# A change to a kernel

A Trainium2 kernel in raw Bass for eight cores. Each change is traced through the code before it is run; then its result is given, and at the end why.

## The reference

~~~python
import jax, jax.numpy as jnp
from jax import lax
import numpy as np
D_MODEL = 1024
BATCH = 32
SEQ = 256
DEPTH = 1
DEC_BATCH = 8
DEC_SEQ = 4096
PAST_LEN = 512
GRID_W = 64
D_RNN = 1024
RNN_HEADS = 16
RNN_HEAD_DIM = D_RNN // RNN_HEADS
CONV_W = 4
CONV_LEFT = 2
LRU_C = 8.0
D_GMLP = 1024
GMLP_GROUPS = 8
GMLP_GROUP_DIM = D_GMLP // GMLP_GROUPS
CHUNK = 128
D_FF = 2816
N_MOD = 9
EPS = 1e-6
IN_COLS = 2 * D_RNN + 2 * D_GMLP + 2 * D_MODEL
IN_SPLITS = (D_RNN, 2 * D_RNN, 2 * D_RNN + D_GMLP, 2 * D_RNN + 2 * D_GMLP,
             2 * D_RNN + 2 * D_GMLP + D_MODEL)
kernel_name = "hybrid_rglru_gmlp_diffusion_step"
def rms_norm(x, g):
    xf = x.astype(jnp.float32)
    y = xf * lax.rsqrt(jnp.mean(xf * xf, axis=-1, keepdims=True) + EPS)
    return (y * g.astype(jnp.float32)).astype(x.dtype)
def modulate(x, g, shift, scale):
    return rms_norm(x, g) * (1 + scale) + shift
def grid_pos_embed(n_tokens, dtype):
    rows = n_tokens // GRID_W
    t = jnp.arange(rows * GRID_W)
    r = (t // GRID_W).astype(jnp.float32)
    col = (t % GRID_W).astype(jnp.float32)
    q = D_MODEL // 4
    freqs = 1.0 / (10000.0 ** (jnp.arange(q, dtype=jnp.float32) / q))
    ang_r = r[:, None] * freqs
    ang_c = col[:, None] * freqs
    pe = jnp.concatenate([jnp.sin(ang_r), jnp.cos(ang_r), jnp.sin(ang_c), jnp.cos(ang_c)], axis=-1)
    return pe.astype(dtype)
def swiglu(x, w_gate, w_up, w_down):
    return (jax.nn.silu(x @ w_gate) * (x @ w_up)) @ w_down
def centred_dwconv(x, w, b):
    T = x.shape[1]
    xp = jnp.pad(x, ((0, 0), (CONV_LEFT, CONV_W - 1 - CONV_LEFT), (0, 0)))
    out = xp[:, 0:T] * w[0]
    for k in range(1, CONV_W):
        out = out + xp[:, k:k + T] * w[k]
    return out + b
def _lru_combine(lhs, rhs):
    a1, b1 = lhs
    a2, b2 = rhs
    return a1 * a2, a2 * b1 + b2
def rg_lru(x, h0, w_r, b_r, w_i, b_i, lam, reverse):
    B, T, _ = x.shape
    xh = x.reshape(B, T, RNN_HEADS, RNN_HEAD_DIM)
    r = jax.nn.sigmoid(jnp.einsum('bthi,hij->bthj', xh, w_r).reshape(B, T, D_RNN) + b_r)
    i = jax.nn.sigmoid(jnp.einsum('bthi,hij->bthj', xh, w_i).reshape(B, T, D_RNN) + b_i)
    log_a = (LRU_C * r.astype(jnp.float32)) * jax.nn.log_sigmoid(lam.astype(jnp.float32))
    a = jnp.exp(log_a)
    mult = jnp.sqrt(jnp.maximum(-jnp.expm1(2.0 * log_a), 0.0))
    bx = mult * (i * x).astype(jnp.float32)
    a_cum, b_cum = lax.associative_scan(_lru_combine, (a, bx), reverse=reverse, axis=1)
    h = a_cum * h0[:, None].astype(jnp.float32) + b_cum
    return h.astype(x.dtype)
def chunk_gmlp(u, v, g_v, w_s, b_s):
    B, T, _ = v.shape
    n = T // CHUNK
    vn = rms_norm(v, g_v).reshape(B, n, CHUNK, GMLP_GROUPS, GMLP_GROUP_DIM)
    mixed = jnp.einsum('gpq,bnqgc->bnpgc', w_s, vn) + b_s.T[None, None, :, :, None]
    return u * mixed.reshape(B, T, D_GMLP)
def mixer(h, h0_f, h0_b, p):
    z = h @ p['w_in']
    xr, gr, u, v, ga, gb = jnp.split(z, IN_SPLITS, axis=-1)
    xr = centred_dwconv(xr, p['conv_w'], p['conv_b'])
    hf = rg_lru(xr, h0_f, p['w_r'][0], p['b_r'][0], p['w_i'][0], p['b_i'][0], p['lam'][0], False)
    hb = rg_lru(xr, h0_b, p['w_r'][1], p['b_r'][1], p['w_i'][1], p['b_i'][1], p['lam'][1], True)
    y_rnn = jax.nn.gelu(gr) * (hf + hb)
    y_g = chunk_gmlp(jax.nn.gelu(u), jax.nn.gelu(v), p['gmlp_norm'], p['w_s'], p['b_s'])
    merged = jax.nn.sigmoid(ga) * (y_rnn @ p['w_br']) + jax.nn.sigmoid(gb) * (y_g @ p['w_bg'])
    return merged @ p['w_out'], hf[:, -1], hb[:, 0]
def trunk_layer(x, cond, h0_f, h0_b, p):
    m = (jax.nn.silu(cond) @ p['w_mod'] + p['b_mod']).reshape(cond.shape[0], N_MOD, 1, D_MODEL)
    sh1, sc1, g1 = m[:, 0], m[:, 1], m[:, 2]
    sh2, sc2, g2 = m[:, 3], m[:, 4], m[:, 5]
    sh3, sc3, g3 = m[:, 6], m[:, 7], m[:, 8]
    x = x + 0.5 * g1 * swiglu(modulate(x, p['norm1'], sh1, sc1), p['ff1_gate'], p['ff1_up'], p['ff1_down'])
    y, hf, hb = mixer(modulate(x, p['norm2'], sh2, sc2), h0_f, h0_b, p)
    x = x + g2 * y
    x = x + 0.5 * g3 * swiglu(modulate(x, p['norm3'], sh3, sc3), p['ff2_gate'], p['ff2_up'], p['ff2_down'])
    return x, hf, hb
def setup_inputs(seed: int = 0) -> dict:
    key = jax.random.key(seed)
    ks = jax.random.split(key, 40)
    nrm = lambda k, shape, s: jax.random.normal(k, shape, jnp.float32) * s
    gain = lambda k, shape: 1.0 + 0.02 * jax.random.normal(k, shape, jnp.float32)
    L = DEPTH
    a0 = jax.random.uniform(ks[18], (L, 2, D_RNN), jnp.float32, 0.9, 0.999)
    return {
        "x_prompt": nrm(ks[0], (BATCH, SEQ, D_MODEL), 1.0),
        "x_sample": nrm(ks[1], (DEC_BATCH, DEC_SEQ, D_MODEL), 1.0),
        "state_rnn_fwd": nrm(ks[2], (DEC_BATCH, DEPTH, D_RNN), 1.0),
        "state_rnn_bwd": nrm(ks[3], (DEC_BATCH, DEPTH, D_RNN), 1.0),
        "c": nrm(ks[4], (DEC_BATCH, D_MODEL), 1.0),
        "c_ctx": nrm(ks[5], (D_MODEL,), 1.0),
        "w_mod": nrm(ks[6], (L, D_MODEL, N_MOD * D_MODEL), D_MODEL ** -0.5),
        "b_mod": nrm(ks[7], (L, N_MOD * D_MODEL), 0.02),
        "norm1": gain(ks[8], (L, D_MODEL)),
        "norm2": gain(ks[9], (L, D_MODEL)),
        "norm3": gain(ks[10], (L, D_MODEL)),
        "ff1_gate": nrm(ks[11], (L, D_MODEL, D_FF), D_MODEL ** -0.5),
        "ff1_up": nrm(ks[12], (L, D_MODEL, D_FF), D_MODEL ** -0.5),
        "ff1_down": nrm(ks[13], (L, D_FF, D_MODEL), D_FF ** -0.5),
        "w_in": nrm(ks[14], (L, D_MODEL, IN_COLS), D_MODEL ** -0.5),
        "conv_w": nrm(ks[15], (L, CONV_W, D_RNN), CONV_W ** -0.5),
        "conv_b": nrm(ks[16], (L, D_RNN), 0.02),
        "w_r": nrm(ks[17], (L, 2, RNN_HEADS, RNN_HEAD_DIM, RNN_HEAD_DIM), RNN_HEAD_DIM ** -0.5),
        "b_r": nrm(ks[19], (L, 2, D_RNN), 0.02),
        "w_i": nrm(ks[20], (L, 2, RNN_HEADS, RNN_HEAD_DIM, RNN_HEAD_DIM), RNN_HEAD_DIM ** -0.5),
        "b_i": nrm(ks[21], (L, 2, D_RNN), 0.02),
        "lam": jnp.log(a0 / (1.0 - a0)),
        "gmlp_norm": gain(ks[22], (L, D_GMLP)),
        "w_s": nrm(ks[23], (L, GMLP_GROUPS, CHUNK, CHUNK), CHUNK ** -0.5),
        "b_s": gain(ks[24], (L, GMLP_GROUPS, CHUNK)),
        "w_br": nrm(ks[25], (L, D_RNN, D_MODEL), D_RNN ** -0.5),
        "w_bg": nrm(ks[26], (L, D_GMLP, D_MODEL), D_GMLP ** -0.5),
        "w_out": nrm(ks[27], (L, D_MODEL, D_MODEL), D_MODEL ** -0.5),
        "ff2_gate": nrm(ks[28], (L, D_MODEL, D_FF), D_MODEL ** -0.5),
        "ff2_up": nrm(ks[29], (L, D_MODEL, D_FF), D_MODEL ** -0.5),
        "ff2_down": nrm(ks[30], (L, D_FF, D_MODEL), D_FF ** -0.5),
        "norm_f": gain(ks[31], (D_MODEL,)),
    }
def reference(x_prompt, x_sample, state_rnn_fwd, state_rnn_bwd, c, c_ctx,
              w_mod, b_mod, norm1, norm2, norm3, ff1_gate, ff1_up, ff1_down,
              w_in, conv_w, conv_b, w_r, b_r, w_i, b_i, lam, gmlp_norm, w_s, b_s,
              w_br, w_bg, w_out, ff2_gate, ff2_up, ff2_down, norm_f):
    def layer_params(l):
        return dict(w_mod=w_mod[l], b_mod=b_mod[l], norm1=norm1[l], norm2=norm2[l], norm3=norm3[l],
                    ff1_gate=ff1_gate[l], ff1_up=ff1_up[l], ff1_down=ff1_down[l],
                    w_in=w_in[l], conv_w=conv_w[l], conv_b=conv_b[l],
                    w_r=w_r[l], b_r=b_r[l], w_i=w_i[l], b_i=b_i[l], lam=lam[l],
                    gmlp_norm=gmlp_norm[l], w_s=w_s[l], b_s=b_s[l],
                    w_br=w_br[l], w_bg=w_bg[l], w_out=w_out[l],
                    ff2_gate=ff2_gate[l], ff2_up=ff2_up[l], ff2_down=ff2_down[l])
    xc = x_prompt
    zeros = jnp.zeros((x_prompt.shape[0], D_RNN), x_prompt.dtype)
    st_f, st_b = [], []
    for l in range(DEPTH):
        xc, hf, hb = trunk_layer(xc, c_ctx[None], zeros, zeros, layer_params(l))
        st_f.append(hf)
        st_b.append(hb)
    y_prompt = rms_norm(xc, norm_f)
    new_state_rnn_fwd = jnp.stack(st_f, axis=1)
    new_state_rnn_bwd = jnp.stack(st_b, axis=1)
    xs = x_sample + grid_pos_embed(x_sample.shape[1], x_sample.dtype)[None]
    for l in range(DEPTH):
        xs, _, _ = trunk_layer(xs, c, state_rnn_fwd[:, l], state_rnn_bwd[:, l], layer_params(l))
    y_sample = rms_norm(xs, norm_f)
    return (y_prompt, y_sample, new_state_rnn_fwd, new_state_rnn_bwd)
~~~

## The kernel

This version passes the check below. Parts that the changes do not touch are left out, as marked.

~~~python
import contextlib
import math
import numpy as np
import concourse.bass as bass
import concourse.mybir as mybir
from concourse.bass_utils import run_bass_kernel_spmd
F32 = mybir.dt.float32
BF16 = mybir.dt.bfloat16
I32 = mybir.dt.int32
AF = mybir.ActivationFunctionType
ALU = mybir.AluOpType
D = 1024
DFF = 2816
NJ = DFF // 128
NT = 10
# ... lines 16 to 35 left out
class Prog:
    ENG = ("pe", "act", "dve", "pool", "sp")
# ... lines 38 to 42 left out
    def add(self, eng, emit, reads=(), writes=(), dma=False, dur=0.1, tbl=None, cost=0.0, vbs=()):
# ... lines 44 to 59 left out
        for k in reads:
# ... lines 61 to 63 left out
            r.append(i)
# ... lines 65 to 69 left out
        self.ops.append(dict(eng=eng, emit=emit, dma=dma, deps=deps, dur=dur, tbl=tbl, cost=cost, vbs=vbs, t=self.now, i=i))
    def schedule(self, nbanks, lat, dma_lat, switch, bias):
# ... lines 72 to 75 left out
        for i, op in enumerate(ops):
            left[i] = len(op["deps"])
            for d in op["deps"]:
                succ[d].append(i)
# ... lines 80 to 84 left out
        for i in range(n):
            if left[i] == 0:
                ready[ops[i]["eng"]].append(i)
# ... lines 88 to 92 left out
        while len(order) < n:
# ... lines 94 to 109 left out
            t0, e = best
            pick = None
            for i in ready[e]:
                op = ops[i]
                if max(free[e], rt[i]) > t0:
                    continue
                if e == "pe":
                    o = len(opens(op))
                    if o and (len(banks) < o or sorted(banks)[o - 1][0] > t0):
# ... lines 119 to 140 left out
            end = t0 + dur
            free[e] = end
            if op["dma"]:
                st = max(end, dma_free)
                dma_free = st + op["cost"]
                end = dma_free + dma_lat
            for v in op["vbs"]:
                v.left -= 1
                v.users.append(i)
                if v.left == 0:
                    banks.append((end + lat, v.b, v))
            order.append(i)
            op["sim"] = (t0, end)
            for j in succ[i]:
# ... lines 155 to 157 left out
                if left[j] == 0:
                    ready[ops[j]["eng"]].append(j)
# ... lines 160 to 162 left out
        for i in order:
            op = ops[i]
            op["deps"] = {newpos[d] for d in op["deps"]}
            out.append(op)
        self.ops = out
        self.end = max(free.values())
    def build(self, nc, stack, dma_ring):
# ... lines 170 to 172 left out
        for i, op in enumerate(ops):
            if op["dma"]:
# ... lines 175 to 180 left out
                dma_ops[e].append(i)
# ... lines 182 to 185 left out
        for i, op in enumerate(ops):
# ... lines 187 to 189 left out
            for d in sorted(op["deps"], reverse=True):
# ... lines 191 to 201 left out
                waits.append(d)
# ... lines 203 to 260 left out
        def _(e):
            run("sp", e)
def build_nc():
# ... lines 264 to 271 left out
    xin = din("xin", [NT, 128, 4096])
# ... lines 273 to 277 left out
    yout = dout("yout", [NT, 128, 4096])
# ... lines 279 to 288 left out
    HFS = dscr("HFS", [8, 128, 5120], F32)
# ... lines 290 to 292 left out
    with contextlib.ExitStack() as top:
        INFO = {}
        cur = [16640]
        def al(name, shape, dt, at=None):
# ... lines 297 to 305 left out
        def keys(ap):
            if isinstance(ap, Lazy):
                return [("vb", ap.vb.i)]
            st = ap.ap
            row = st[0][0]
            lo = hi = ap.offset % row
            for step, n in st[1:]:
# ... lines 313 to 377 left out
        def cp(eng, out, in_):
            P.add(eng, lambda e: e.tensor_copy(out=out, in_=in_), ks(in_), ks(out), dur=0.12 + 0.0005 * cols(out))
        def memset(eng, ap, val):
            P.add(eng, lambda e: e.memset(ap, val), (), ks(ap), dur=0.1 + 0.0005 * cols(ap))
        ISSUE = {"sp": 0.08, "act": 0.08, "pool": 0.9}
# ... lines 383 to 388 left out
        def ld(eng, out, in_, r=(), cast=False):
            P.add(eng, lambda e: e.dma_start(out=out, in_=in_), list(r), ks(out), dma=True, dur=ISSUE[eng],
                  cost=dcost(out, 2.6 if cast else 1.0))
        def st(eng, out, in_, w=()):
            P.add(eng, lambda e: e.dma_start(out=out, in_=in_), ks(in_), list(w), dma=True, dur=ISSUE[eng], cost=dcost(in_, 1.0))
        XG = [al("XG%d" % i, [128, 8, 512], F32) for i in range(2)]
# ... lines 395 to 397 left out
        ZB = al("ZB", [128, 8, 512], BF16)
# ... lines 399 to 421 left out
        PF = Pool("F", {"TH": (8, 520, F32, o), "TI": (8, 520, F32, o + 16640), "BB": (3, 520, F32, o + 33280),
                        "XC": (3, 520, F32, o + 39520), "XCB": (2, 528, BF16, o + 45760), "HF": (3, 512, F32, o + 39520)})
# ... lines 424 to 431 left out
        x0, x1 = off(XG[0]), off(XG[1])
# ... lines 433 to 435 left out
        PC.r["WX"].append(al("CWX1", [128, 1024], BF16, at=x0 + 12416))
# ... lines 437 to 459 left out
        STF = al("STF", [128, 4, 8], F32)
        STB = al("STB", [128, 4, 8], F32)
# ... lines 462 to 465 left out
        HFL = al("HFL", [128, 8], F32)
        CAR = al("CAR", [128, 2, 8], F32)
# ... lines 468 to 480 left out
        def piece(kind, idx, first=False):
# ... lines 482 to 484 left out
            if first:
                ld("pool", slot[:, 0:n], WSRC[kind][idx], cast=True)
                if kind != "mod":
                    st("sp", WSCR[kind][idx], slot[:, 0:n], [("W", kind, idx)])
            else:
                ld("sp", slot[:, 0:n], WSCR[kind][idx], [("W", kind, idx)])
            return slot
        def precast(kind, idx):
            P.add("pool", lambda e: e.dma_start(out=WSCR[kind][idx], in_=WSRC[kind][idx]), [], [("W", kind, idx)], dma=True)
        def mod_group(i):
            b = nb()
            for h in range(2):
                w = piece("mod", 2 * i + h, True)
                def emit(e, w=w, h=h):
                    ins = None
                    for m in range(4):
                        for kc in range(8):
                            ins = e.matmul(PS[:, b.b, (4 * h + m) * 2:(4 * h + m) * 2 + 2],
                                           lhsT=w[:, kc * 512 + m * 128:kc * 512 + (m + 1) * 128], rhs=SB2[:, kc, :],
                                           start=(kc == 0), stop=(kc == 7))
                    return ins
                P.add("pe", emit, ks(w[:], SB2[:]), ks(bank(b)), dur=2.1, vbs=(b,))
            for c_ in range(2):
                pv = Lazy(b, lambda q, c_=c_: PS[:, q, 0:16].rearrange("p (r c) -> p r c", c=2)[:, :, c_])
                tt("dve", MOD[:, c_, 8 * i:8 * i + 8], pv, VT[:, R_BMOD + 8 * i:R_BMOD + 8 * i + 8], ALU.add)
                k = i // 3
                if i % 3 == 1:
                    stt(NS[:, c_, k, :], MOD[:, c_, 8 * i:8 * i + 8], 1.0, VT[:, R_N1 + 8 * k:R_N1 + 8 * k + 8], ALU.add, ALU.mult)
                elif i % 3 == 2:
                    ts("dve", GH[:, c_, k, :], MOD[:, c_, 8 * i:8 * i + 8], 0.5, None, ALU.mult)
        def norm_sq(xg, hh):
            act(SQ[:, 4 * hh:4 * hh + 4, :], xg[:, 4 * hh:4 * hh + 4, :], AF.Square)
# ... lines 517 to 523 left out
        def norm_apply(t, xg, k, rs, out, m):
            c_ = cond(t)
            tm = temp()
            stt(tm[:], xg[:, m, :], NS[:, c_, k, m:m + 1], rs[:], ALU.mult, ALU.mult)
            act(out[:, m, :], tm[:], AF.Identity, bias=sh_ap(c_, k, m))
        def pos_add(t, xg, m):
            if t >= 8:
                return
            v = xg[:, m, :].rearrange("p (a b) -> p a b", b=64)
# ... lines 533 to 555 left out
        def ff_d(which, tiles, first):
            def step(m):
                w = piece("wd%d" % which, m, first)
                for (t, xg, h) in tiles:
# ... lines 560 to 566 left out
                    stt(xg[:, m, :], bank(b), GH[:, cond(t), 0 if which == 1 else 2, m:m + 1], xg[:, m, :], ALU.mult, ALU.add)
# ... lines 568 to 574 left out
        def wx_keys(i):
            return [("W", "wx", i, q) for q in range(4)]
        def wx_slice(pl, c, first):
# ... lines 578 to 580 left out
            if first:
                ld("pool", sl[:], WSRC["wx"][i][:, src], cast=True)
                st("sp", WSCR["wx"][i][:, src], sl[:], [("W", "wx", i, q)])
            else:
                ld("sp", sl[:], WSCR["wx"][i][:, src], [("W", "wx", i, q)])
            return sl, 0
        def conv(pl, p, c, hm, w, o, jobs):
# ... lines 588 to 592 left out
            W = width(p)
            if p < 8:
                if p == 0:
                    memset("dve", xr[:, 0:3], 0.0)
                else:
                    cp("dve", xr[:, 0:3], XRC[:, c, 0:3])
                act(xr[:, 3:515], bank(b), AF.Copy)
                if p < 7:
                    act(XRC[:, c, 0:3], bankc(b, 509, 512), AF.Copy)
                else:
                    memset("dve", xr[:, 515:516], 0.0)
                src = [xr[:, k:k + W] for k in range(4)]
                dst = xc[:, 0:W]
            else:
                x3 = xr[:, 0:518].rearrange("p (s l) -> p s l", l=259)
                memset("dve", x3[:, :, 0:2], 0.0)
                memset("dve", x3[:, :, 258:259], 0.0)
                act(x3[:, :, 2:258], Lazy(b, lambda q: PS[:, q, :].rearrange("p (s l) -> p s l", l=256)), AF.Copy)
                src = [x3[:, :, k:k + 256] for k in range(4)]
                dst = xc[:, 0:512].rearrange("p (s l) -> p s l", l=256)
            ts("dve", dst, src[0], vt(R_CW + c), vt(R_CB + c), ALU.mult, ALU.add)
            for k in range(1, 4):
                stt(dst, src[k], vt(R_CW + 8 * k + c), dst, ALU.mult, ALU.add)
            act(xcb[:, 0:W], xc[:, 0:W], AF.Copy)
            jobs[(p, c)] = (xc, xcb)
        def gate(pl, p, c, d, xcv, jobs, s0=0, W=512):
            xc, xcb = xcv
            dc = 8 * d + c
            th = pl.get("TH")
            ti = pl.get("TI")
            spans = [(0, 512)] + ([(512, 513)] if W > 512 else [])
            for lo, hi in spans:
                for kind, dst, hb in ((0, th, HBR), (1, ti, HBI)):
                    b = nb()
                    mm(bankc(b, 0, hi - lo), [(BD[:, d, kind, c, :], xcb[:, s0 + lo:s0 + hi])],
                       [BD[:, d, kind, c, :], xcb[:, s0 + lo:s0 + hi]])
                    act(dst[:, lo:hi], bankc(b, 0, hi - lo), AF.Tanh, bias=hb[:, dc:dc + 1], scale=0.5)
            jobs[(p, c, d)] = dict(th=th, ti=ti, W=W, xc=xc[:, s0:s0 + W], dc=dc)
        def ix(j):
            W = j["W"]
            stt(j["ti"][:, 0:W], j["ti"][:, 0:W], 1.0, j["xc"], ALU.add, ALU.mult)
        def ex1(pl, j):
            W, dc = j["W"], j["dc"]
            A = j["th"][:, 0:W]
            act(A, A, AF.Exp, bias=L4[:, dc:dc + 1], scale=L4[:, dc:dc + 1])
            j["bb"] = pl.get("BB")
            stt(j["bb"][:, 0:W], A, 0.99999994, A, ALU.min, ALU.mult)
        def ex2(j):
            B = j["bb"][:, 0:j["W"]]
            act(B, B, AF.Ln, bias=ONEC[:, 0:1], scale=-1.0)
        def ex3(j):
            B = j["bb"][:, 0:j["W"]]
            act(B, B, AF.Exp, bias=LNH[:, 0:1], scale=0.5)
        def bx(j):
            W = j["W"]
            tt("dve", j["bb"][:, 0:W], j["bb"][:, 0:W], j["ti"][:, 0:W], ALU.mult)
        def scan(out, a, b, init):
# ... lines 650 to 683 stand in the diff
        def weave(main, sides):
            sides = sorted(sides, key=lambda x: x[0])
            k = 0
            t = 0.0
            t0 = clock[0]
            for dur, f in main:
                while k < len(sides) and sides[k][0] <= t:
                    P.now = t0 + sides[k][0]
                    sides[k][1]()
                    k += 1
                P.now = t0 + t
                f()
                t += dur
            while k < len(sides):
                P.now = t0 + sides[k][0]
                sides[k][1]()
                k += 1
            clock[0] = t0 + t
            P.now = clock[0]
        tk8 = lambda t: t[:].rearrange("p a b -> p (a b)")
        def ld_x(t, xg):
            ld("sp", tk8(xg), xin[t])
        def st_xa(eng, t, xg):
            st(eng, XA[t], tk8(xg), [("XA", t)])
        def ld_xa(t, xg):
            ld("sp", tk8(xg), XA[t], [("XA", t)])
        def st_hm(t, hm):
            st("pool", HMS[t], tk8(hm), [("HM", t)])
        def ld_hm(t):
            ld("sp", tk8(HM), HMS[t], [("HM", t)])
        def norm_sides(t, k, xg, rs, out, tq0, tq1, tm, ta, da, sq=None):
            r = [] if tq0 is None else [(tq0, lambda: norm_sq(xg, 0))]
            r += [(tq1, lambda: norm_sq(xg, 1)), (tm, lambda: norm_rs(norm_mm(), rs))]
            for m in range(8):
                r.append((ta + da * m, lambda m=m: norm_apply(t, xg, k, rs, out, m)))
            return r
        def final_sides(t, xg, rs, tq0, tq1, tm, ta, da):
            def yf(m):
                stt(xg[:, m, :], xg[:, m, :], VT[:, R_NF + m:R_NF + m + 1], rs[:], ALU.mult, ALU.mult)
# ... lines 723 to 729 stand in the diff
        def gr_steps(Ts, first):
            held = {}
            def step(T, c):
                if c not in held:
                    held[c] = held[c + 1] = held[c + 2] = held[c + 3] = piece("wg", c // 4, first)
                w = held[c]
                o = (c % 4) * 1024
                b = nb()
                hm = T["hm"]
                mm(bank(b), [(w[:, o + kc * 128:o + (kc + 1) * 128], hm[:, kc, :]) for kc in range(8)], [w[:], hm[:]])
                act(T["gg"][:, c, :], bank(b), AF.Gelu_apprx_tanh)
            return [(1.75, lambda T=T, c=c: step(T, c)) for T in Ts for c in range(8)]
        def v_steps(Ts, first):
            held = {}
            def step(T, n):
                if "w" not in held:
                    held["w"] = [piece("wv", 0, first), piece("wv", 1, first)]
                hm, vn = T["hm"], T["vn"]
                gvs = []
                r = 4 * (T["t"] % 2) + n
                for h in range(2):
                    w = held["w"][h]
                    b = nb()
                    gv = temp()
                    mm(bank(b), [(hm[:, kc, n * 128:(n + 1) * 128], w[:, kc * 512:(kc + 1) * 512]) for kc in range(8)],
                       [hm[:], w[:]], claim=(gv[:],))
                    act(gv[:], bank(b), AF.Gelu_apprx_tanh)
                    act(vn[:, n, h * 512:(h + 1) * 512], gv[:], AF.Square, accum=SSV[:, 2 * r + h:2 * r + h + 1])
                    gvs.append(gv)
                tt("dve", RSV[:, r:r + 1], SSV[:, 2 * r:2 * r + 1], SSV[:, 2 * r + 1:2 * r + 2], ALU.add)
                ts("dve", RSV[:, r:r + 1], RSV[:, r:r + 1], 1.0 / D, EPS, ALU.mult, ALU.add)
                tt("pool", RSV[:, r:r + 1], RSV[:, r:r + 1], NEGH[:, 0:1], ALU.pow)
                for h in range(2):
                    stt(vn[:, n, h * 512:(h + 1) * 512], gvs[h][:], RSV[:, r:r + 1], GVB[:, h * 512:(h + 1) * 512], ALU.mult, ALU.mult)
            return [(3.5, lambda T=T, n=n: step(T, n)) for n in range(4) for T in Ts]
        def u_steps(Ts, first):
            held = {}
            gu = {}
            lag = 3 if len(Ts) == 1 else 1
            def um(T, g):
                if g % 4 == 0 and (g, "w") not in held:
                    held["w"] = piece("wu", g // 4, first)
                    held[(g, "w")] = 1
                w = held["w"]
                o = (g % 4) * 1024
                b = nb()
                hm = T["hm"]
                t = gu[(T["t"], g)] = UT[(g * len(Ts) + Ts.index(T)) % 4]
                mm(bank(b), [(w[:, o + kc * 128:o + (kc + 1) * 128], hm[:, kc, :]) for kc in range(8)], [w[:], hm[:]], claim=(t[:],))
                act(t[:], bank(b), AF.Gelu_apprx_tanh)
            def mix(T, g):
                b = nb()
                vn = T["vn"]
# ... lines 783 to 787 left out
                        ins = e.matmul(PS[:, b.b, n * 128:(n + 1) * 128], lhsT=vn[:, n, g * 128:(g + 1) * 128],
                                       rhs=WST[:, g, :], start=False, stop=(n == 3))
                    return ins
                P.add("pe", emit, ks(ONES[:], BSH[:], WST[:], vn[:]), ks(bank(b)), dur=0.5, vbs=(b,))
                tt("dve", T["yg"][:, g, :], gu[(T["t"], g)][:], bank(b), ALU.mult)
            def step(g):
                if g < 8:
                    for T in Ts:
                        um(T, g)
                if 0 <= g - lag < 8:
                    for T in Ts:
                        mix(T, g - lag)
            return [(2.4 * len(Ts), lambda g=g: step(g)) for g in range(8 + lag)]
        def f_steps(loop, Ts, first):
            held = {}
            kind = "f1" if loop == 1 else "f2"
            def step(T, f):
                if f % 2 == 0 and f not in held:
                    held[f] = held[f + 1] = piece(kind, f // 2, first)
                w = held[f]
                hm, m2 = T["hm"], T["m2"]
                o = (f % 2) * 2048
                bg = nb()
                bo = nb()
                ta = temp()
                mm(bank(bg), [(w[:, o + kc * 128:o + (kc + 1) * 128], hm[:, kc, :]) for kc in range(8)], [w[:], hm[:]], claim=(ta[:],))
                o += 1024
                src = T["yg"] if loop == 1 else T["gg"]
                mm(bank(bo), [(w[:, o + kc * 128:o + (kc + 1) * 128], src[:, kc, :]) for kc in range(8)], [w[:], src[:]], before=bg)
                act(ta[:], bank(bg), AF.Tanh, scale=0.5)
                if loop == 1:
                    stt(m2[:, f, :], ta[:], 1.0, bank(bo), ALU.add, ALU.mult)
                else:
                    m1 = temp()
                    stt(m1[:], ta[:], 1.0, bank(bo), ALU.add, ALU.mult)
                    tt("dve", T["yg"][:, f, :], m1[:], m2[:, f, :], ALU.add)
            return [(3.5, lambda T=T, f=f: step(T, f)) for f in range(8) for T in Ts]
        def out_steps(Ts, first):
            held = {}
            def step(T, m):
                if m % 4 == 0 and m not in held:
                    held[m] = held[m + 1] = held[m + 2] = held[m + 3] = piece("wo", m // 4, first)
                w = held[m]
                xg = T["xg"]
                o = (m % 4) * 1024
                b = nb()
                mg = T["yg"]
                mm(bank(b), [(w[:, o + kc * 128:o + (kc + 1) * 128], mg[:, kc, :]) for kc in range(8)], [w[:], mg[:]])
                stt(xg[:, m, :], bank(b), GH[:, cond(T["t"]), 1, m:m + 1], xg[:, m, :], ALU.mult, ALU.add)
# ... lines 837 to 843 stand in the diff
        memset("dve", ONEC[:], 1.0)
        memset("dve", LNH[:], math.log(0.5))
        memset("dve", EPSC[:], EPS)
        for c_ in range(2):
            act(SB2[:, :, c_], VT[:, 8 * c_:8 * c_ + 8], AF.Silu)
        sg_ = TMP[0][:, 0:16]
        act(sg_, VT[:, R_LAM:R_LAM + 16], AF.Sigmoid)
        act(LL[:], sg_, AF.Ln)
# ... lines 852 to 863 stand in the diff
        FR = SCR[:, 32:34]
        RI = al("RI", [128, 64], I32, at=hoff[0] + 128)
        RV = SCR[:, 64:128]
        ANG = SCR[:, 256:512].rearrange("p (a b) -> p a b", b=64)
        TQ = SCR[:, 512:768].rearrange("p (a b) -> p a b", b=64)
        KI = al("KI", [128, 4, 64], I32, at=hoff[0] + 1024)
        KF = SCR[:, 768:1024].rearrange("p (a b) -> p a b", b=64)
        CM = SCR[:, 1024:1280].rearrange("p (a b) -> p a b", b=64)
        P.add("pool", lambda e: e.iota(QI[:], [[128, 2]], base=0, channel_multiplier=1), (), ks(QI[:]))
        P.add("pool", lambda e: e.iota(RI[:], [[1, 64]], base=0, channel_multiplier=0), (), ks(RI[:]))
        cp("dve", QF, QI[:])
        cp("dve", RV, RI[:])
        act(FR, QF, AF.Exp, scale=-math.log(10000.0) / 256.0)
        for q2 in range(2):
            ts("dve", ANG[:, q2, :], RV, FR[:, q2:q2 + 1], None, ALU.mult)
        ts("dve", ANG[:, 2:4, :], ANG[:, 0:2, :], math.pi / 2, None, ALU.add)
        ts("dve", TQ, ANG, 1.0 / (2 * math.pi), 0.5, ALU.mult, ALU.add)
        cp("dve", KI[:], TQ)
        cp("dve", KF, KI[:])
        tt("dve", CM, KF, TQ, ALU.is_gt)
        tt("dve", KF, KF, CM, ALU.subtract)
        stt(ANG, KF, -2 * math.pi, ANG, ALU.mult, ALU.add)
        ts("dve", ANG, ANG, 3.14159, -3.14159, ALU.min, ALU.max)
        act(TAB[:], ANG, AF.Sin)
        for m in range(8):
            norm_apply(8, XG[0], 0, RS[0], XM, m)
        for m in range(8):
            norm_apply(9, XG[1], 0, RS[1], YG, m)
        def bsh():
            hi = BSH[0:1, :, :].rearrange("o g p -> o (g p)")
            cp("dve", hi, GVB[0:1, :])
            lo = TMP[0]
            lob = al("BSLO", [1, D], BF16, at=INFO[lo[:].name][0])
            tt("dve", lob[:], GVB[0:1, :], hi, ALU.subtract)
            st("sp", BSHS[0:1, :], hi, ["BSHS0"])
            st("sp", BSHS[1:2, :], lob[:], ["BSHS1"])
        def consts():
            ld("sp", BSH[:].rearrange("o g p -> o (g p)"), BSHS[:, :], ["BSHS0", "BSHS1"])
            ld("sp", GVB[:], gvb_d[:, :])
            ld("pool", WST[:].rearrange("p g q -> p (g q)"), wst_d[:, :])
            for d in range(2):
                ld("pool", BD[:, d].rearrange("p a c n -> p (a c n)"), bd_d[d])
        T8 = TC(8, 0, HM, YG, ZB, XG[1])
        T9 = TC(9, 1, XM, SQ, G9, XG[0])
        sides = [(20, bsh), (60, lambda: ld_x(0, XGT)), (150, consts),
                 (62, lambda: mod_group(2)), (120, lambda: mod_group(3)), (165, lambda: mod_group(4))]
        for m in range(8):
            sides.append((90 + 2 * m, lambda m=m: pos_add(0, XGT, m)))
        sides += norm_sides(0, 0, XGT, RS[0], ZB, 108, 112, 118, 122, 3)
        sides.append((150, lambda: st("sp", XM3[2], tk8(ZB), [("XM3", 2)])))
        sides.append((205, lambda: norm_sq(XG[0], 0)))
        weave(ff_gu(1, [(XM, H[0]), (YG, H[1])], True) + ff_d(1, [(8, XG[0], H[0]), (9, XG[1], H[1])], True), sides)
        norm_sq(XG[0], 1)
        norm_rs(norm_mm(), RS[0])
        for m in range(8):
            norm_apply(8, XG[0], 1, RS[0], HM, m)
        st_xa("sp", 8, XG[0])
        J = {}
        def c_front(c):
            w, o = wx_slice(PC, c, True)
            for T in (T8, T9):
                conv(PC, T["t"], c, T["hm"], w, o, J)
        def c_gates(c):
            for d in range(2):
                for T in (T8, T9):
                    gate(PC, T["t"], c, d, J[(T["t"], c)], J)
        def jobs(c):
            return [J[(t, c, d)] for d in range(2) for t in (8, 9)]
        def c_ix(c):
            for j in jobs(c):
                ix(j)
        def c_e1(c):
            for j in jobs(c):
                ex1(PC, j)
        def c_e2(c):
            for j in jobs(c):
                ex2(j)
            for j in jobs(c):
                ex3(j)
        def c_scan(c):
            for j in jobs(c):
                bx(j)
            for t in (8, 9):
                scan_f(t, c, J[(t, c, 0)])
            for t in (8, 9):
                scan_b(t, c, J[(t, c, 1)])
# ... lines 950 to 956 stand in the diff
            norm_rs(norm_mm(), RS[1])
            for m in range(8):
                norm_apply(9, XG[1], 1, RS[1], XM, m)
            st_xa("sp", 9, XG[1])
        sides = [(0, n9), (15, lambda: c_front(0)), (26, lambda: c_gates(0)), (30, lambda: c_ix(0))]
# ... lines 962 to 968 stand in the diff
        sides += [(100, lambda: mod_group(5)), (165, lambda: mod_group(6)), (215, lambda: mod_group(7))]
        Ts = [T8, T9]
        main = gr_steps(Ts, True) + v_steps(Ts, True) + u_steps(Ts, True) + f_steps(1, Ts, True)
        weave(main, sides)
        ld_xa(8, XG[1])
        main = f_steps(2, Ts, True) + out_steps(Ts, True)
        sides = [(56.5, lambda: ld_xa(9, XG[0])), (56.6, lambda: ld("sp", tk8(XM), XM3[2], [("XM3", 2)]))]
        sides += [(72, lambda: st("pool", XB[0], tk8(XG[1]), [("XB", 0)]))]
        weave(main, sides)
        def n1_sides(t, xg, tl):
            r = [(tl, lambda: ld_x(t, xg))]
            for m in range(8):
                r.append((50 + 1.4 * m, lambda m=m: pos_add(t, xg, m)))
            r += norm_sides(t, 0, xg, RS[0], XM, 62, 66, 70, 77, 2.2)
            return r
        for A in range(8):
            xg = XG[A % 2]
            xo = XG[1 - A % 2]
            p = A - 1
            main = ff_gu(1, [(XM, H[0])], False) + ff_d(1, [(A, xg, H[0])], False)
            if A == 0:
                sides = norm_sides(8, 2, XG[1], RS[0], HM, 0.1, 0.2, 4, 6, 1.2) + norm_sides(9, 2, XG[0], RS[1], ZB, 4.1, 4.2, 8, 16, 1.2)
                sides += [(17, lambda: st("pool", XM3[0], tk8(HM), [("XM3", 0)])), (26, lambda: st("pool", XM3[1], tk8(ZB), [("XM3", 1)])), (0.1, lambda: st("pool", XB[1], tk8(XG[0]), [("XB", 1)])),
                          (28, lambda: ld_x(0, XG[0])), (30, lambda: mod_group(8))]
                for m in range(8):
                    sides.append((40 + 1.2 * m, lambda m=m: pos_add(0, XG[0], m)))
            else:
                sides = norm_sides(p, 1, xo, RS[1], HM, None, 0.1, 5, 6, 1.4)
                sides += [(0.2, lambda p=p, xo=xo: st_xa("pool", p, xo)), (18, lambda p=p: st_hm(p, HM))]
                held = {}
                def fconv(p, c, held):
                    if c % 4 == 0:
                        slot = held["w"] = WR[wcnt[0] % NW]
                        wcnt[0] += 1
                        ld("sp", slot[:], WSCR["wx"][c // 4], wx_keys(c // 4))
                    conv(PF, p, c, HM, held["w"], (c % 4) * 1024, J)
                    a, n, s0 = win(p)
                    st("pool", XCS[c][:, a:a + n], J[(p, c)][0][:, s0:s0 + n], [("XC", c, p)])
                def fscan(p, c):
                    j = J[(p, c, 0)]
# ... lines 1009 to 1015 stand in the diff
                    ex2(j)
                    ex3(j)
                for c in range(8):
                    t0 = 19 + 5.6 * c
                    sides += [(t0, lambda p=p, c=c, held=held: fconv(p, c, held)),
                              (t0 + 7.9, lambda p=p, c=c: gate(PF, p, c, 0, J[(p, c)], J)),
                              (t0 + 12.9, lambda p=p, c=c: ix(J[(p, c, 0)])),
                              (77 + 4.5 * c, lambda p=p, c=c: fe1(p, c)), (82.5 + 4.5 * c, lambda p=p, c=c: fscan(p, c))]
            if A < 7:
                sides += n1_sides(A + 1, xo, 30)
            else:
                sides += [(30, lambda: ld("sp", tk8(YG), XM3[1], [("XM3", 1)])), (60, lambda: ld("sp", tk8(XG[0]), XB[0], [("XB", 0)])),
                          (77, lambda: ld("sp", tk8(XM), XM3[0], [("XM3", 0)]))]
            sides.append((100, lambda xg=xg: norm_sq(xg, 0)))
            weave(main, sides)
        T7 = TC(7, 0, HM, YG, ZB, XG[0])
        T6 = TC(6, 0, HM, YG, ZB, XG[1])
        Ts = {t: TC(t, 0, HM, YG, ZB, XG[(7 - t) % 2]) for t in range(8)}
        T7, T6 = Ts[7], Ts[6]
        main = (ff_gu(2, [(XM, H[0]), (YG, H[1])], True) + ff_d(2, [(8, XG[0], H[0]), (9, XG[1], H[1])], True)
                + v_steps([T7], False) + u_steps([T7], False) + f_steps(1, [T7], False) + f_steps(2, [T7], False)
                + out_steps([T7], False) + v_steps([T6], False) + u_steps([T6], False) + gr_steps([T6], False))
        sides = norm_sides(7, 1, XG[1], RS[1], HM, None, 0.1, 7, 8, 1.4)
        sides += [(0.2, lambda: st_xa("sp", 7, XG[1])), (30, lambda: ld("sp", tk8(XG[1]), XB[1], [("XB", 1)]))]
        g7 = [f for _, f in gr_steps([T7], False)]
        for c in range(8):
            sides.append((22 + 0.01 * c + (7 if c >= 4 else 0), g7[c]))
        def d_front(c):
            w, o = wx_slice(PD, c, False)
            conv(PD, 7, c, HM, w, o, J)
            cp("dve", XCL[:, c:c + 1], J[(7, c)][0][:, 0:1])
        def d_gates(c):
            xcv = J[(7, c)]
            gate(PD, 7, c, 0, xcv, J, 0, 513)
            gate(PD, 7, c, 1, xcv, J, 1, 512)
        def d_each(c, f):
            for d in range(2):
                f(J[(7, c, d)])
        def d_e2(c):
            d_each(c, ex2)
            d_each(c, ex3)
        def d_scan(c):
            jf, jb = J[(7, c, 0)], J[(7, c, 1)]
            bx(jf)
# ... lines 1060 to 1067 stand in the diff
                      (t0 + 12, lambda c=c: d_each(c, lambda j: ex1(PD, j))), (t0 + 13, lambda c=c: d_e2(c)), (t0 + 17, lambda c=c: d_scan(c))]
        sides += final_sides(8, XG[0], RS[0], 205, 228, 231, 233, 1.6)
        sides += final_sides(9, XG[1], RS[1], 243, 244, 249, 252, 1.6)
        sides += [(255, lambda: ld_xa(7, XG[0])), (324.5, lambda: ld_hm(6))]
        sides += norm_sides(7, 2, XG[0], RS[1], XM, 334, 339, 344, 346, 2.2)
        weave(main, sides)
        st("pool", stf_d[:, :], STF[:].rearrange("p a b -> p (a b)"))
        st("pool", stb_d[:, :], STB[:].rearrange("p a b -> p (a b)"))
        HFB = {}
        def b_ldxc(p, c):
            xc = PF.get("XC")
            xcb = PF.get("XCB")
            n = 511 if p == 6 else 512
            ld("pool", xc[:, 0:n], XCS[c][:, 512 * p:512 * p + n], [("XC", c, p)] + ([("XC", c, p + 1)] if p < 6 else []))
            if p == 6:
                cp("dve", xc[:, 511:512], XCL[:, c:c + 1])
            J[(p, c)] = (xc, xcb)
        def b_ldhf(p, c):
            hf = HFB[c] = PF.get("HF")
            n = 511 if p == 6 else 512
            ld("pool", hf[:, 0:n], HFS[c][:, 512 * p:512 * p + n], [("HF", c, p)] + ([("HF", c, p + 1)] if p < 6 else []))
            if p == 6:
                cp("dve", hf[:, 511:512], HFL[:, c:c + 1])
        def b_gate(p, c):
            xc, xcb = J[(p, c)]
            act(xcb[:, 0:512], xc[:, 0:512], AF.Copy)
            gate(PF, p, c, 1, J[(p, c)], J)
        def b_e1(p, c):
            j = J[(p, c, 1)]
            ex1(PF, j)
            ex2(j)
            ex3(j)
        def b_scan(p, c):
            j = J[(p, c, 1)]
            bx(j)
            scan_b(p, c, j)
            yr(c, j, HFB[c][:, 0:512], ZB)
        for A in range(7, -1, -1):
            xg = Ts[A]["xg"]
            main = ff_gu(2, [(XM, H[0])], False) + ff_d(2, [(A, xg, H[0])], False)
            sides = final_sides(A, xg, RS[0], 100, 114, 118, 121, 2.4)
            if A >= 1:
                B = A - 1
                T = Ts[B]
                main += f_steps(1, [T], False) + f_steps(2, [T], False) + out_steps([T], False)
                for c in range(8):
                    t0 = 6 + 8.3 * c
                    sides += [(t0 - 10, lambda B=B, c=c: b_ldxc(B, c)), (t0, lambda B=B, c=c: b_gate(B, c)),
                              (t0 + 7.5, lambda B=B, c=c: ix(J[(B, c, 1)])),
                              (74 + 4.5 * c, lambda B=B, c=c: b_ldhf(B, c)),
                              (77 + 4.5 * c, lambda B=B, c=c: b_e1(B, c)), (82.5 + 4.5 * c, lambda B=B, c=c: b_scan(B, c))]
                sides.append((40, lambda B=B, T=T: ld_xa(B, T["xg"])))
                sides += norm_sides(B, 2, T["xg"], RS[1], XM, 178, 186, 190, 193, 2.2)
                if A >= 2:
                    C = A - 2
                    sides.append((170.5, lambda C=C: ld_hm(C)))
# ... lines 1124 to 1126 left out
        P.build(nc, top, {"sp": 16, "act": 4, "pool": 16, "pe": 1, "dve": 1})
    return nc
def make_in_maps(inputs):
# ... lines 1130 to 1136 left out
    def colpieces(mats, per):
        out = []
        n = mats[0].shape[1] // 128
        for q in range(0, n, per):
            parts = []
            for i in range(q, q + per):
                for m_ in mats:
                    parts.append(kn(m_[:, i * 128:(i + 1) * 128]).reshape(128, -1))
            out.append(np.concatenate(parts, axis=1))
        return np.ascontiguousarray(np.stack(out))
    def gu(wg, wu):
        out = []
        for jp in range(11):
            q = slice(jp * 256, (jp + 1) * 256)
            out.append(np.concatenate([kn(wg[:, q]).reshape(128, -1), kn(wu[:, q]).reshape(128, -1)], axis=1))
# ... lines 1152 to 1191 left out
    for b in range(8):
# ... lines 1193 to 1199 left out
        m["xin"] = np.ascontiguousarray(x)
        m["vecs"] = np.ascontiguousarray(v.T)
        maps.append(m)
    return maps
def kernel(**inputs):
# ... lines 1205 to 1211 left out
    for b in range(8):
        r = res.results[b]
        y = np.asarray(r["yout"], dtype=np.float32).reshape(NT, 128, 8, 512).transpose(0, 3, 2, 1).reshape(NT * 512, D)
# ... lines 1215 to 1219 left out
~~~

## The check

Each version is built for the chip and then run in the instruction-level simulator with its race detector on. The run must end, and the outputs must be finite and agree with the reference within bounds. A version can fail by a data race, a semaphore race, a deadlock, NaN or inf, wrong values, a read of memory that it has not written, or a refusal by the build. The simulator fills memory that was never written with NaN and refuses most reads of bytes that still belong to an earlier tile. The race detector takes semaphore waits and drains, with what follows from them, as order. Queue order serves between TensorE's matmuls and transposes, except in the row-tile case below; on another engine it does not order a compute instruction's write after an earlier compute instruction's read, whatever the distance. It also counts as data races, when nothing orders them, two engines on one PSUM bank and 32-partition quadrant, reads included; two matmuls from different row tiles of one tiling mode into one bank and quadrant; and two Pool instructions in which different Q7 cores both read or both write the same 16 partitions, the cores being counted from each operand's start partition. A wait on an engine's compute instruction covers its earlier compute instructions. Most reads of SBUF or PSUM bytes last written under another tensor's name are refused, padding included.

## Change 1, to the kernel above

~~~diff
--- before.py
+++ after.py
@@ -650,34 +650,32 @@
             P.add("dve", lambda e: e.tensor_tensor_scan(out=out, data0=a, data1=b, initial=init, op0=ALU.mult, op1=ALU.add),
                   ks(a, b, init), ks(out), dur=0.2 + 0.0021 * cols(out))
         def scan_f(p, c, j):
-            bb, A, W = j["bb"], j["th"], j["W"]
+            bb, A, W, h = j["bb"], j["th"], j["W"], j["ti"]
             if p < 8:
                 s0 = 1 if p == 0 else 0
                 init = vt(R_SF + c) if p == 0 else CAR[:, 0, c:c + 1]
-                scan(bb[:, s0:W], A[:, s0:W], bb[:, s0:W], init)
+                scan(h[:, s0:W], A[:, s0:W], bb[:, s0:W], init)
                 if p < 7:
-                    cp("dve", CAR[:, 0, c:c + 1], bb[:, W - 1:W])
+                    cp("dve", CAR[:, 0, c:c + 1], h[:, W - 1:W])
             else:
                 for s_ in range(2):
                     q = slice(256 * s_, 256 * s_ + 256)
-                    scan(bb[:, q], A[:, q], bb[:, q], 0.0)
-                cp("dve", STF[:, 2 * (p - 8):2 * (p - 8) + 2, c], bb[:, 0:512].rearrange("p (s l) -> p s l", l=256)[:, :, 255])
+                    scan(h[:, q], A[:, q], bb[:, q], 0.0)
+                cp("dve", STF[:, 2 * (p - 8):2 * (p - 8) + 2, c], h[:, 0:512].rearrange("p (s l) -> p s l", l=256)[:, :, 255])
         def scan_b(p, c, j):
-            bb, A = j["bb"], j["th"]
+            bb, A, h = j["bb"], j["th"], j["ti"]
             if p < 8:
                 init = vt(R_SB + c) if p == 7 else CAR[:, 1, c:c + 1]
-                r = bb[:, 0:512][:, ::-1]
-                scan(r, A[:, 0:512][:, ::-1], r, init)
+                scan(h[:, 0:512][:, ::-1], A[:, 0:512][:, ::-1], bb[:, 0:512][:, ::-1], init)
                 if p > 0:
-                    cp("dve", CAR[:, 1, c:c + 1], bb[:, 0:1])
+                    cp("dve", CAR[:, 1, c:c + 1], h[:, 0:1])
             else:
                 for s_ in range(2):
                     q = slice(256 * s_, 256 * s_ + 256)
-                    r = bb[:, q][:, ::-1]
-                    scan(r, A[:, q][:, ::-1], r, 0.0)
-                cp("dve", STB[:, 2 * (p - 8):2 * (p - 8) + 2, c], bb[:, 0:512].rearrange("p (s l) -> p s l", l=256)[:, :, 0])
+                    scan(h[:, q][:, ::-1], A[:, q][:, ::-1], bb[:, q][:, ::-1], 0.0)
+                cp("dve", STB[:, 2 * (p - 8):2 * (p - 8) + 2, c], h[:, 0:512].rearrange("p (s l) -> p s l", l=256)[:, :, 0])
         def yr(c, jb, hf, g):
-            bb = jb["bb"][:, 0:512]
+            bb = jb["ti"][:, 0:512]
             tt("dve", bb, bb, hf, ALU.add)
             tt("dve", g[:, c, :], g[:, c, :], bb, ALU.mult)
         clock = [0.0]
@@ -723,7 +721,10 @@
             r = [(tq0, lambda: norm_sq(xg, 0)), (tq1, lambda: norm_sq(xg, 1)), (tm, lambda: norm_rs(norm_mm(), rs))]
             for m in range(8):
                 r.append((ta + da * m, lambda m=m: yf(m)))
-            r.append((ta + 8 * da, lambda: st("pool", yout[t], tk8(xg), [("Y", t)])))
+            for q in range(4 if t == 0 else 1):
+                n = 2 if t == 0 else 8
+                r.append((ta + da * (q * n + n - 0.5), lambda q=q, n=n: st("sp" if t == 0 else "pool", yout[t][:, q * n * 512:(q + 1) * n * 512],
+                                                                           xg[:, q * n:(q + 1) * n, :].rearrange("p a b -> p (a b)"), [("Y", t, q)])))
             return r
         def TC(t, i, hm, yg, gg, xg):
             return dict(t=t, vn=VN[i], m2=M2[i], hm=hm, yg=yg, gg=gg, xg=xg)
@@ -837,7 +838,6 @@
             return [(1.75, lambda T=T, m=m: step(T, m)) for T in Ts for m in range(8)]
         ld("sp", VT[:], vecs[:, :])
         ld_x(8, XG[0])
-        ld_x(9, XG[1])
         ld("sp", GVB[0:1, :], bs_d[:, :])
         memset("dve", ONES[:], 1.0)
         memset("dve", NEGH[:], -0.5)
@@ -852,12 +852,13 @@
         ts("dve", L4[:], LL[:], 4.0, None, ALU.mult)
         ts("dve", HBR[:], VT[:, R_BR:R_BR + 16], 0.5, None, ALU.mult)
         ts("dve", HBI[:], VT[:, R_BI:R_BI + 16], 0.5, None, ALU.mult)
+        mod_group(0)
+        mod_group(1)
+        ld("pool", tk8(XG[1]), xin[9])
         for i in range(2):
             norm_sq(XG[i], 0)
             norm_sq(XG[i], 1)
             norm_rs(norm_mm(), RS[i])
-        mod_group(0)
-        mod_group(1)
         QI = al("QI", [128, 2], I32, at=hoff[0])
         SCR = al("SCR", [128, 2048], F32, at=hoff[0] + 4096)
         QF = SCR[:, 0:2]
@@ -950,7 +951,7 @@
         def c_yr(c):
             for T in (T8, T9):
                 t = T["t"]
-                yr(c, J[(t, c, 1)], J[(t, c, 0)]["bb"][:, 0:512], T["gg"])
+                yr(c, J[(t, c, 1)], J[(t, c, 0)]["ti"][:, 0:512], T["gg"])
         def n9():
             norm_sq(XG[1], 0)
             norm_sq(XG[1], 1)
@@ -962,7 +963,7 @@
         for c in range(8):
             t0 = 34 + 22 * c
             sides += [(t0, lambda c=c: c_e1(c)), (t0 + 3.5, lambda c=c: c_e2(c)), (t0 + 9, lambda c=c: c_scan(c)),
-                      (t0 + 17, lambda c=c: c_yr(c))]
+                      (t0 + 12, lambda c=c: c_yr(c))]
             if c < 7:
                 sides += [(t0 + 3, lambda c=c: c_front(c + 1)), (t0 + 13, lambda c=c: c_gates(c + 1)),
                           (t0 + 18, lambda c=c: c_ix(c + 1))]
@@ -1009,7 +1010,7 @@
                     bx(j)
                     scan_f(p, c, j)
                     a, n, s0 = win(p)
-                    st("pool", HFS[c][:, a:a + n], j["bb"][:, s0:s0 + n], [("HF", c, p)])
+                    st("pool", HFS[c][:, a:a + n], j["ti"][:, s0:s0 + n], [("HF", c, p)])
                 def fe1(p, c):
                     j = J[(p, c, 0)]
                     ex1(PF, j)
@@ -1060,8 +1061,8 @@
             bx(jb)
             scan_f(7, c, jf)
             scan_b(7, c, jb)
-            cp("dve", HFL[:, c:c + 1], jf["bb"][:, 0:1])
-            yr(c, jb, jf["bb"][:, 1:513], ZB)
+            cp("dve", HFL[:, c:c + 1], jf["ti"][:, 0:1])
+            yr(c, jb, jf["ti"][:, 1:513], ZB)
         for c in range(8):
             t0 = 36 + 22 * c
             sides += [(t0, lambda c=c: d_front(c)), (t0 + 7, lambda c=c: d_gates(c)), (t0 + 10, lambda c=c: d_each(c, ix)),
~~~

### Trace

1. Hunks in order.
- `scan_f`, `scan_b`: the scan output moves from `bb` (in place) to `h = j["ti"]`. The copies to `CAR`, `STF`, `STB` read `h`.
- `yr`: adds into `jb["ti"][:, 0:512]`.
- `final_sides`: the `yout` store is cut into four on "sp" for `t == 0`, otherwise one on "pool", at time `ta + da*(q*n + n - 0.5)`, with keys `("Y", t, q)`.
- Setup: `ld_x(9, XG[1])` leaves the sp queue. `mod_group(0)` and `mod_group(1)` come before the norms, then `ld("pool", tk8(XG[1]), xin[9])`.
- `c_yr` reads forward `ti` and moves from `t0 + 17` to `t0 + 12`.
- `fscan` stores `HFS` from `ti`. `d_scan` takes `HFL` and the forward half from `jf["ti"]`.

2. Hazards inside one job. `bx(j)` emits `bb = bb * ti` on dve. `scan` then reads `A`, `bb`, `init` and writes `ti`. Could the scan overwrite `ti` while `bx` still reads it? The scan reads the `bb` that `bx` wrote, so its read-after-write dependency makes it wait on `bx` itself, and completion of `bx` includes its read of `ti`. In `d_scan` the order is `bx(jf)`, `bx(jb)`, `scan_f`, `scan_b`, and each scan depends on its own `bx`. The write is declared by `ks(out)`, the reads by `ks(a, b, init)`. The scan has no overlapping input and output any more.

3. Widths. `TI` in `PF` is 520 columns. `gate` fills `ti[:, 0:W]` and `ix` rewrites it. For p=0, W=512, the scan covers 1..511 and column 0 keeps the finite `ix` value. By the conv alignment (data begins at `xr[:, 3]`, left pad 2), column 0 is token -1, so `win(0)` should skip it; `win` is left out, but the same `s0` previously skipped unscanned column 0 of `bb`, which held the `bx` value. For p=3: scan 0..511, carry from column 511. For p=7: W=513, `HFL` takes column 0 (token 3583), `yr` takes columns 1..512. The backward job has W=512 and is read 0..511. All are written under the `ti` name first.

4. Is the `STB`/`CAR` copy safe against `yr`, which rewrites the same `h` on dve? `cp` reads `h[:, 0:1]` through `ks(in_)`, and the add writes through `tt`, which declares its output. The lines of `add` that turn a recorded reader into a dependency are partly left out; `for k in reads: ... r.append(i)` shows that readers are recorded. The pair has the shape that `bb` had, only under another name, and the copy and add now carry the `ti` keys.

5. Slot rotation in the prompt phase, which is where a longer `ti` life could lose data. Each c takes four `TI` slots: two cores of work (t=8, 9) times two directions. c=0: gates 26, `c_ix` 30, e1 34, scan 43, yr 46, next gates 47. If `PC` has only four `TI` slots (its line is left out; four are already live together between gates and scan), gates(1) would overwrite slot 0. At the old yr time of 51 that would come before the read. With `(t0 + 12, ...)` the yr is emitted first, since `weave` sorts by time and emits in that order. c=3: t0=100, yr 112, gates 113. c=7: t0=188, yr 200, no next gates. The later ACT Tanh write then depends on the dve readers by key.

6. Does the earlier `c_yr` still find `T["gg"]` written? `gr_steps` has 16 steps of 1.75, ending at 28, and the first yr is at 46. For c=7 every step is long emitted. `f_steps(2)` reads `gg` in a later weave, after all sides are flushed.

7. Forward pass over `PF`. Eight `TI` slots, one get per c. Gates at 26.9 + 5.6c (last 66.1), scans and `HFS` stores at 82.5 + 4.5c (last 114). The ninth get falls in the next weave at 26.9, after all eight stores in program order. The DMA reads `ti` with `ks(in_)`, so the next Tanh on slot 0 depends on that DMA's completion rather than on queue order. `BB` (3 slots): fe1 at 77, 81.5, 86, against scan(0) at 82.5. Slot 0 returns at fe1(3) = 90.5, later than scan(0).

8. Backward pass. Gates at 6 + 8.3c, last 64.1. `b_scan` from 82.5 to 114 does bx, scan and yr together. The eight slots are again not reused before. `HF` shares bytes with `XC`: last `ix` of `xc` is at 71.6, first `b_ldhf` at 74. `yr` reads `HFB[c]` and `ti`, disjoint regions (o + 39520 against o + 16640 to 33280).

9. d phase. Two `TI` gets at t0+7, scan and yr at t0+17, next gets at t0+29. Even two slots suffice.

10. `final_sides`. For t=0, da=2.4: `yf(1)` at +2.4, store 0 at +3.6; `yf(3)` at +7.2, store 1 at +8.4; `yf(7)` at +16.8, store 3 at +18. Slices are 1024 columns each against `xg[:, 2q:2q+2, :]`, shape [128, 1024], covering 4096. Otherwise the store stands at +7.5·da, after `yf(7)` at +7·da. The lambda binds q and n by default arguments, and t, xg are parameters. For t=8 the store is at 245 and `ld_xa(7, XG[0])` at 255. The four stores touch disjoint DRAM. No printed line reads a `("Y", ...)` key. DMA from SP on an SBUF source without cast is legal.

11. Setup. Does `mod_group(0)` have its inputs? `SB2` is written by the Silu activations before, `VT` by the first load. `NS` for k=0 comes from `mod_group(1)`, before `norm_apply(8, ...)`. `XG[1]` is first read by `norm_sq(XG[1], 0)`, which follows the new load in program order and depends on its keys. Source and destination are both taken as F32 as before, and a GpSimd DMA is allowed either way. `ld_x(9)` is replaced, not duplicated. `H` scratch for iota is untouched by the mod groups. The mod and norm banks are virtual and assigned in `schedule`, whose PE branch checks free banks.

12. Operand rules: scan operands all lie in SBUF from partition 0, so no differing quadrants. Names add no space, as no new tensor is allocated.

13. Weighing. The riskiest new access is `c_yr` reading `ti` of both directions across the gate rotation; `(t0 + 12, lambda c=c: c_yr(c))` before `t0 + 13` closes it. The unseen parts are the `PC` counts, `win` and the dependency pruning. No printed line shows a failure, so a pass is expected.

Verdict before the run: it passes the check (chance of passing: 88 in 100).

### Result

The version passed the check. It also gave the right result on a Trainium2 chip.

## Why change 1 passed

A near version gave wrong values:

~~~text
output 0 (32, 256, 1024): relative error 6.393e-01 (under 2e-2 is asked for); farthest at (9, 115, 512): -2.9501900672912598 for 6.220606803894043
output 1 (8, 4096, 1024): relative error 4.750e-03 (under 2e-2 is asked for); farthest at (6, 1805, 141): -0.5979555249214172 for -0.6714051365852356
output 2 (32, 1, 1024): relative error 3.222e-03 (under 2e-2 is asked for); farthest at (21, 0, 136): 0.5833620429039001 for 0.6325135231018066
output 3 (32, 1, 1024): relative error 2.826e-01 (under 2e-2 is asked for); farthest at (19, 0, 546): 18.994552612304688 for 14.375843048095703
~~~

From that version to this one:

~~~diff
--- before.py
+++ after.py
@@ -964,5 +964,5 @@
             t0 = 34 + 22 * c
             sides += [(t0, lambda c=c: c_e1(c)), (t0 + 3.5, lambda c=c: c_e2(c)), (t0 + 9, lambda c=c: c_scan(c)),
-                      (t0 + 17, lambda c=c: c_yr(c))]
+                      (t0 + 12, lambda c=c: c_yr(c))]
             if c < 7:
                 sides += [(t0 + 3, lambda c=c: c_front(c + 1)), (t0 + 13, lambda c=c: c_gates(c + 1)),
~~~

The scan result of a job now lives in `j["ti"]`, and `yr` reads it there and adds into it in place. In the prompt phase it must therefore survive until `c_yr(c)`. The next tenant of those slots comes from `c_gates(c + 1)` at `t0 + 13`, whose `pl.get("TI")` and Tanh refill the buffers. `weave` sorts the sides by time, and dependencies follow that program order. `(t0 + 12, lambda c=c: c_yr(c))` puts read and add before the refill: 46 against 47 for c=0.

The near version had `t0 + 17`, so gates(c+1) came first. `yr` then read the next c's Tanh values and added into them in place, before `c_ix(c + 1)` at `t0 + 18`. Keys order such accesses faithfully, so no race appears, only wrong values.

The message fits. Output 0 is off by 6.393e-01. Output 3, the backward states, is off by 2.826e-01, because `yr` writes into `jb["ti"]`, which is by then a backward gate of c+1. Output 2 is right at 3.222e-03, since forward `ti` is only read. Output 1 uses `PF` and `PD` and is right. That pattern fits four `TI` slots in `PC`, a likely count because its line is left out. Before the change `yr` used `bb`, whose next get is `c_e1(c + 1)` at `t0 + 22`, after `t0 + 17`.

The trace in hindsight. The forecast was right. Step 5 decided it: gates(1) at 47, yr at 46, the old yr time at 51. No conclusion here is false, but step 5 misnames t=8 and t=9 as "two cores of work": they are two prompt tiles that the same program handles, and the count of four `TI` gets per c stands. Step 5 names only the lost read; the near version's output 3 shows that the in-place add also spoilt the next backward gates. Step 5 rested on the left-out `PC` slot count, step 4 on the left-out lines of `add`, step 3 on `win`, and step 11 takes the dtype of `xin` from the left-out `din` (`XG` is printed as F32). The pass settles these for the simulator; the near version's pattern makes four `TI` slots likely, and the chip run gave the right result as well.

To carry over. When a result moves into a different rotating buffer, compare the emission time of its last read, and of any in-place write, with the next get of that buffer's tag, not of the old one; dependencies by key keep a wrong program order without any race report.
